# A change to a kernel

A Trainium2 kernel in raw Bass. Each change is traced through the code before it is run; then its result is given, and at the end why.

## The inputs

From the reference program:

~~~python
D_MODEL = 1024
BATCH = 1
SEQ = 1024
DEPTH = 2
DEC_BATCH = 8
DEC_SEQ = 8
PAST_LEN = 512
PAGE_SIZE = 128
N_META = 16
BLOCK = 128
N_EVEN = (DEPTH + 1) // 2
N_ODD = DEPTH // 2
H_A = 8
DH_A = 64
W_A = H_A * DH_A
SB_BIAS_LO = 5.0
SB_BIAS_HI = 9.0
H_B = 8
DH_B = 64
W_B = H_B * DH_B
R_DECAY = 64
R_ICLR = 64
R_GATE = 128
B_COLS = 3 * W_B + R_DECAY + R_ICLR + R_GATE
AB_COLS = 3 * W_A + B_COLS
H_C = 4
DK_C = 128
DV_C = 256
QK_C = H_C * DK_C
V_C = H_C * DV_C
CONV_W = 4
C_COLS = 2 * QK_C + V_C + 2 * H_C + V_C
D_FF = math.ceil(8 * D_MODEL / 3 / 256) * 256
RMS_EPS = 1e-6
GN_EPS = 64e-5
kernel_name = 'sb_rwkv7_mlstm_hybrid_step'
~~~

The reference program's inputs, by name, type and shape:

~~~text
x_prompt: float32 [1, 1024, 1024]
x_sample: float32 [8, 8, 1024]
cache_k: float32 [1, 40, 128, 8, 64]
cache_v: float32 [1, 40, 128, 8, 64]
page_table: int32 [8, 4]
state_wkv: float32 [1, 8, 8, 64, 64]
state_shift: float32 [1, 8, 1792]
state_mlstm_c: float32 [1, 8, 4, 128, 256]
state_mlstm_n: float32 [1, 8, 4, 128]
state_mlstm_m: float32 [1, 8, 4]
state_conv: float32 [1, 8, 3, 1024]
meta_tokens: float32 [16, 1024]
g_mix_pre: float32 [2, 1024]
g_mix_post: float32 [2, 1024]
g_ffn_pre: float32 [2, 1024]
g_ffn_post: float32 [2, 1024]
w_in_ab: float32 [1, 1024, 3328]
w_out_ab: float32 [1, 1024, 1024]
sb_bias: float32 [1, 8]
rwkv_mu: float32 [1, 1792]
rwkv_w0: float32 [1, 512]
rwkv_w_decay_up: float32 [1, 64, 512]
rwkv_a0: float32 [1, 512]
rwkv_w_iclr_up: float32 [1, 64, 512]
rwkv_w_gate_up: float32 [1, 128, 512]
rwkv_k_k: float32 [1, 512]
rwkv_k_a: float32 [1, 512]
rwkv_r_k: float32 [1, 512]
rwkv_ln_w: float32 [1, 512]
rwkv_ln_b: float32 [1, 512]
w_in_c: float32 [1, 1024, 3080]
conv_w: float32 [1, 4, 1024]
conv_b: float32 [1, 1024]
mlstm_b_i: float32 [1, 4]
mlstm_b_f: float32 [1, 4]
mlstm_norm_w: float32 [1, 1024]
w_out_c: float32 [1, 1024, 1024]
w_ffn_gate: float32 [2, 1024, 2816]
w_ffn_up: float32 [2, 1024, 2816]
w_ffn_down: float32 [2, 2816, 1024]
~~~

## The kernel

This version passes the check below. Parts that the changes do not touch are left out, as marked.

~~~python
from contextlib import ExitStack
from itertools import accumulate
from math import exp
import concourse.bass as bass
from concourse import mybir
ALU = mybir.AluOpType
ACT = mybir.ActivationFunctionType
F32 = mybir.dt.float32
F32R = mybir.dt.float32r
I32 = mybir.dt.int32
ds = bass.ds
P = 128
# ... lines 13 to 17 left out
TS = NSEQ * LSEQ
T = TP + TS
NCH = 3
# ... lines 21 to 35 left out
class Stage:
# ... lines 37 to 53 left out
    def sb(self, name, shape, dt=F32):
        return self.ctx.enter_context(self.nc.sbuf_tensor(f"{self.name}_{name}", shape, dt))
# ... lines 56 to 79 left out
CONSTANTS = ("ident", "neg_tri", "earlier", "up_to", "later_row", "ones", "neg_ones", "pair_ones")
SAMPLE_CONSTANTS = ("same_seq", "same_seq_earlier", "same_seq_up_to", "same_seq_later_row")
GAINS = ("g_mix_pre", "g_mix_post", "g_ffn_pre", "g_ffn_post")
def load_tokens(nc, c, a, xT, gains, rstd, shift_in, first_weights):
    built = [
        ("ident", 0.0, 1.0, ALU.not_equal, 1, -1),
# ... lines 86 to 92 left out
    with Stage(nc, "load") as s:
        x_in, shift_src = s.sb("x_in", [P, N, D_MODEL]), s.sb("shift_src", [NSEQ, B_TILES * P])
        sq, ysum, eps = s.sb("sq", [P, 2, KT, P]), s.sb("ysum", [P, T]), s.sb("eps", [P, 1])
        ps = s.ctx.enter_context(nc.psum_tensor("load_ps", [P, 3, KT, P], F32))
        sum_ps = s.ctx.enter_context(nc.psum_tensor("load_sum_ps", [P, 512], F32))
# ... lines 98 to 102 left out
        halved, added, summed, log_done, rstd_done = (s.sem(k) for k in ("halved", "added", "summed", "log_done", "rstd_done"))
# ... lines 104 to 148 left out
        def _(pe):
            def total(ch):
                pe.wait_ge(added, LAST_OF[ch] + 1)
                if ch:
                    pe.wait_ge(log_done, ch)
                pe.matmul(sum_ps[:, 0:CW], c["ones"][:, :], ysum[:, chunk(ch)], start=True, stop=True).then_inc(summed, 1)
            pe.wait_ge(made, 1)
            for n, (_, rows) in enumerate(TILES):
# ... lines 157 to 160 left out
                for k in range(KT):
                    mm = pe.transpose(ps[:, n % 3, k, 0:rows], x_in[0:rows, n, k * P:k * P + P], c["ident"][0:rows, 0:rows])
# ... lines 163 to 168 left out
            for k in range(B_TILES):
                mm = pe.transpose(shift_turns[:, k, :], shift_src[:, k * P:k * P + P], c["ident"][0:NSEQ, 0:NSEQ])
# ... lines 171 to 173 left out
        def _(act):
            def root(ch):
                at = rstd[:, chunk(ch)]
                act.wait_ge(summed, ch + 1)
                act.activation(at, sum_ps[:, 0:CW], ACT.Ln, bias=eps[:, 0:1], scale=1.0 / D_MODEL).then_inc(log_done, 1)
                act.wait_ge(log_done, ch + 1)
# ... lines 180 to 236 left out
class Sums:
    def __init__(self, s, c, ysum, rstd, banks, by=None):
# ... lines 239 to 241 left out
        self.weighed, self.log_done, self.exp_done, self.rstd_done = (s.sem(n) for n in
# ... lines 243 to 250 left out
    def on_act(self, act):
        act.wait_ge(self.eps_set, 1)
        for ch in range(NCH):
            at = self.rstd[:, chunk(ch)]
            if self.by is None:
                act.wait_ge(self.summed, ch + 1)
                act.activation(at, self.banks(ch), ACT.Ln, bias=self.eps[:, 0:1], scale=1.0 / D_MODEL
                               ).then_inc(self.log_done, 1)
                act.wait_ge(self.log_done, ch + 1)
                act.activation(at, at, ACT.Exp, scale=-0.5).then_inc(self.rstd_done, 1)
            else:
                act.wait_ge(self.weighed, 2 * ch + 2)
                t = self.by[:, ch, :]
                act.activation(t, t, ACT.Ln, bias=self.eps[:, 0:1], scale=1.0 / D_MODEL).then_inc(self.log_done, 1)
                act.wait_ge(self.log_done, ch + 1)
# ... lines 266 to 278 left out
class Added:
# ... lines 280 to 282 left out
    def enter(self, s, c, banks):
# ... lines 284 to 287 left out
        self.summed, self.log_done, self.rstd_done = s.sem("x_summed"), s.sem("x_log"), s.sem("x_rstd")
# ... lines 289 to 300 left out
    def on_act(self, act, between):
# ... lines 302 to 304 left out
        def root(ch):
            at = self.rstd[:, chunk(ch)]
            act.wait_ge(self.summed, ch + 1)
            act.activation(at, self.banks[ch % 2], ACT.Ln, bias=self.eps[:, 0:1], scale=1.0 / D_MODEL).then_inc(self.log_done, 1)
            act.wait_ge(self.log_done, ch + 1)
# ... lines 310 to 343 left out
            if 1 <= n <= len(self.order):
                add(n - 1)
            if n >= LAG:
                low(n - LAG)
            between(n)
    def sum_on_tensor(self, pe, ch, k):
        at, bank = self.y[:, k, chunk(ch)], self.banks[ch % 2]
        if ch == 1:
            pe.wait_ge(self.sq_added, KT - 1)
        if ch == 2:
            pe.wait_ge(self.log_done, 1)
            pe.wait_ge(self.sq_done, ch * KT + k + 1 - self.begin)
        last = ch == 1 or k == KT - 1
# ... lines 357 to 362 stand in the diff
    pe.matmul(out, w_hi, x_hi, start=first, stop=False)
    pe.matmul(out, w_hi, x_lo, start=False, stop=False)
    return pe.matmul(out, w_lo, x_hi, start=False, stop=last)
def project_qkv(nc, name, c, x, ahead, w, store, edge, conv_w, conv_b, conv_state, conv_in):
    n, n_conv = (QK_TILES + V_TILES) // 2, QK_TILES // 2
    PAD = CONV_W - 1
    SEQ_W = PAD + LSEQ
    W = PAD + TP + NSEQ * SEQ_W
    CONV = W - PAD
    CONV_ROWS = NSEQ * PAD
    with Stage(nc, name) as s:
        w_raw = [ahead.raw, s.sb("w_raw", [P, KT, P])]
        w_hi, w_lo = s.sb("w_hi", [P, 2, KT, P], F32R), s.sb("w_lo", [P, 2, KT, P], F32R)
# ... lines 376 to 378 left out
        ps = s.ctx.enter_context(nc.psum_tensor(f"{name}_ps", [P, 2, 3, 512], F32))
        sum_ps = s.ctx.enter_context(nc.psum_tensor(f"{name}_sum_ps", [P, 512], F32))
# ... lines 381 to 389 left out
        x.enter(s, c, (sum_ps[:, 0:CW], conv_ps[:, 0:CW]))
# ... lines 391 to 507 left out
        def _(pe):
# ... lines 509 to 516 left out
                        mm = three_passes(pe, ps[:, p, ch, 0:CW], w_hi[:, p, k, :], w_lo[:, p, k, :],
                                          hi[:, k, chunk(ch)], lo[:, k, chunk(ch)], k == 0, k == KT - 1)
                    mm.then_inc(unit_done[p], 1)
            for p in range(2):
                pe.sem_inc(unit_done[p], 1)
            def first_unit(p, ch, k):
                if ch == 0 and k == 0:
                    pe.wait_ge(lo_done[p], 2)
                if p == 0 and ch * KT + k >= x.begin:
                    pe.wait_ge(x.lo_done, ch * KT + k + 1 - x.begin)
                mm = three_passes(pe, ps[:, p, ch, 0:CW], w_hi[:, p, k, :], w_lo[:, p, k, :],
                                  hi[:, k, chunk(ch)], lo[:, k, chunk(ch)], k == 0, k == KT - 1)
                if k == KT - 1:
# ... lines 530 to 535 stand in the diff
            for ch in (1, 2):
                for k in range(KT):
                    if ch == 2 and k == 3:
                        x.sum_on_tensor(pe, 1, 0)
                    for p in range(2):
                        first_unit(p, ch, k)
                    if ch == 2 and k >= 4:
                        x.sum_on_tensor(pe, 2, k - 4)
            for k in range(4, KT):
                x.sum_on_tensor(pe, 2, k)
            pe.wait_ge(x.log_done, 2)
            pe.wait_ge(rows_in, 16)
            for u in range(QK_TILES):
                mm = pe.transpose(conv_ps[:, u * CONV_ROWS:(u + 1) * CONV_ROWS], conv_rows[:, u * P:u * P + P],
                                  c["ident"][0:CONV_ROWS, 0:CONV_ROWS])
            mm.then_inc(conv_turned, 1)
            for i in range(1, n_conv + 1):
                for p in range(2):
                    unit(i, p, None if i == 1 else i * 4 + 1)
# ... lines 555 to 560 stand in the diff
            for p in range(2):
                pool.sem_inc(saved[p], 1)
            for i in range(n_conv):
                for p in range(2):
                    pool.wait_ge(silu_done[p], i * 2 + 2)
                    u = 2 * i + p
                    pool.dma_start(store[u * P:u * P + P, :], out_sb[:, p, 0:T]).then_inc(stored[p], 16)
                    pool.wait_ge(stored[p], i * 16 + 16)
                    pool.sem_inc(saved[p], 1)
            for i in range(n_conv, n):
                for p in range(2):
                    pool.wait_ge(copied[p], (i - n_conv) * 3 + (n_conv * 4 + 4))
                    u = 2 * i + p
# ... lines 574 to 582 left out
def heads_and_ffn(nc, name, c, hi, lo, ahead, w_out, xT, rstd, post, pre, w_gate, w_up, w_down, mix, post2, pre2, due,
# ... lines 584 to 587 left out
    with Stage(nc, name) as s:
        w_raw = [ahead.raw, s.sb("w_raw", [P, KT, P])]
        w_hi, w_lo = s.sb("w_hi", [P, RING, KT, P], F32R), s.sb("w_lo", [P, RING, KT, P], F32R)
        sums_at = next_address(nc)
        sums = s.sb("sums", [P, 4, KT // 2, P])
        last_hi, last_lo = (nc.alloc_sbuf_tensor_at(f"{name}_last_{x}", [P, KT, P], F32R, offset=sums_at + n * 4 * KT * P)
# ... lines 594 to 597 left out
        ps = s.ctx.enter_context(nc.psum_tensor(f"{name}_ps", [P, 8, 512], F32))
# ... lines 599 to 1367 left out
        def _(pe):
# ... lines 1369 to 1447 left out
            def product(slot, name, bank, first):
                for k in range(HALF):
                    x_hi, x_lo = FORMS[name](k)
                    out, w = ps[:, bank, 0:CW], [part[:, k, :] for part in op_slot(slot)]
# ... lines 1452 to 1489 left out
            def paired_down(j):
# ... lines 1491 to 1499 left out
                        pe.wait_ge(pair_gate, j * UNITS + UNITS)
                    half(d // NCH, d % NCH, 0)
                for d in range(AHEAD):
                    k, ch = d // NCH, d % NCH
                    if d == 0:
                        pe.wait_ge(pair_h_lo, j * UNITS + (NCH + 2 + 3))
                    if d == 2:
                        pe.wait_ge(pair_h_lo, j * UNITS + (2 * NCH + 3))
                    half(k, ch, 1).then_inc(down_mm, 1)
                for d in range(AHEAD, DOWN):
                    k, ch = d // NCH, d % NCH
                    pe.wait_ge(down_added, j * DOWN + (DOWN + bank_before[d] + 1 + 2))
                    if d == HALF * NCH:
# ... lines 1513 to 1518 stand in the diff
                    sum_x(0)
            def last_unit(m, ch):
                u = UNITS + (NCH + ch)
                pe.wait_ge(w_lo_done[m], ROUNDS + 2)
                pe.wait_ge(h_done if m % 2 else gate_scaled, u + 1)
                for k in range(KT):
                    mm = three_passes(pe, ps[:, 3 * (m % 2) + ch, 0:CW], w_hi[:, m % RING, k, :], w_lo[:, m % RING, k, :],
                                      hi[:, k, chunk(ch)], lo[:, k, chunk(ch)], k == 0, k == KT - 1)
                    if m == 2 and ch == 2 and k == 6:
                        sum_y(NCH)
                mm.then_inc(up_mm if m % 2 else gate_mm, 1)
            def last_down(ch):
# ... lines 1531 to 1572 left out
                gate_or_up(0, m)
            pe.wait_ge(x_log, NCH)
            down(0)
            with pe.Fori(0, PAIRED) as j:
                for t in range(2):
                    pair_of_tiles(j, t)
                paired_down(j)
            for m in range(2):
                gate_or_up(LAST, m)
            for gated, down_of in ((0, None), (1, 0), (2, 1), (None, 2)):
                if gated is not None:
                    for m in (2, 3):
                        last_unit(m, gated)
# ... lines 1586 to 1591 stand in the diff
        ps = s.ctx.enter_context(nc.psum_tensor("store_ps", [P, 8, 512], F32))
        scaled, added = s.sem("scaled"), s.sem("added")
        turned, copied, stored = s.sem("turned"), s.sem("copied"), s.sems("stored", 2)
        block = s.block()
        dst = [o["y_prompt"][0, P * j:P * j + P, :] for j in range(SEQ // P)] \
            + [o["y_sample"].rearrange("s t d -> (s t) d")]
        order = [(ch, k) for ch in range(NCH) for k in range(KT)][begin:]
        @block.vector
        def _(dve):
            for n in range(len(order) + 1):
                if n < len(order):
                    ch, k = order[n]
                    at = y[:, k, chunk(ch)]
# ... lines 1605 to 1612 left out
        def _(pe):
            ready = 0
            for n, (at, rows) in enumerate(TILES[1:]):
# ... lines 1616 to 1620 left out
                for half in range(2):
# ... lines 1622 to 1624 left out
                    for k in range(4):
                        t = pe.transpose(ps[0:rows, u % 8, k * P:k * P + P], xT[:, 4 * half + k, at:at + rows],
                                         c["ident"][:, :])
# ... lines 1628 to 1646 left out
def features_to_rows(nc, name, c, src, n, rows, pieces):
    with Stage(nc, name) as s:
        out = s.sb("out", [rows, n * P])
        ps = s.ctx.enter_context(nc.psum_tensor(f"{name}_ps", [P, n, P], F32))
# ... lines 1651 to 1653 left out
        def _(pe):
            for k in range(n):
                pe.transpose(ps[0:rows, k, :], src[:, k, :], c["ident"][:, :]).then_inc(turned, 1)
# ... lines 1657 to 1675 left out
def project_and_prepare(nc, c, a, o, x, xT, x_dram, qk_out, prep, edge, shift_in, carry, mix, first):
# ... lines 1677 to 1705 left out
    with Stage(nc, "ab") as s:
# ... lines 1707 to 1719 left out
        ps = s.ctx.enter_context(nc.psum_tensor("ab_ps", [P, 2, 3, 512], F32))
        extra = s.ctx.enter_context(nc.psum_tensor("prep_ps", [P, 2, 512], F32))
# ... lines 1722 to 1796 left out
        def _(pe):
# ... lines 1798 to 1802 left out
            def small_product(i, name, w, moving):
                ch, bank = int(name[-1]), bank_of[name]
                pe.matmul(extra[:, bank, in_bank], w, moving[:, chunk(ch)], start=True, stop=True).then_inc(pe_done, 1)
            def turn(name, src):
                q, bank = int(name[-1]), bank_of[name]
                for k, (at, rows) in enumerate((full[0:4], full[4:8], (TILES[0], TILES[-1]))[q]):
                    mm = pe.transpose(extra[0:rows, bank, k * P:k * P + P], src[:, at:at + rows], c["ident"][:, :])
# ... lines 1810 to 1819 left out
            def extra_product(i, name):
# ... lines 1821 to 1834 left out
                    if ch == 0:
                        pe.wait_ge(act_done, ACTS("kk_sq", i))
                    small_product(i, name, c["pair_ones"][:, :], norm)
                elif what == "bonus":
                    if ch == 0:
                        pe.wait_ge(dve_done, DVE("rk", i))
                    small_product(i, name, c["pair_ones"][:, :], tmp)
                elif what == "kT":
                    if ch == 0:
                        pe.wait_ge(copied[1], (nth(i, 3) + 1) * 3)
                    turn(name, out_sb[:, 1, :])
                else:
                    if ch == 0:
# ... lines 1848 to 1853 stand in the diff
                    if k == 0:
                        pe.wait_ge(lo_done[slot], 1)
                    for ch in range(NCH):
                        mm = three_passes(pe, ps[:, slot, ch, in_bank], w_hi[:, slot, k, :], w_lo[:, slot, k, :],
                                          hi[:, k, chunk(ch)], lo[:, k, chunk(ch)], k == 0, k == KT - 1)
                        if k == KT - 1:
                            mm.then_inc(unit_done[slot], 1)
            with pe.Fori(0, NPAIR) as i:
                for j in range(6):
                    u, slot = nth(i, j), j % 2
                    pe.wait_ge(lo_done[slot], u + 1)
                    pe.wait_ge(copied[slot], u * 3)
                    for ch in range(NCH):
# ... lines 1867 to 1872 stand in the diff
                ins.then_inc(act_done, 1)
            def split(u, slot):
                act.wait_ge(raw_in[slot], (u + 1) * 16)
                act.wait_ge(unit_done[slot], u * 3)
                act.activation(w_hi[:, slot, :, :], w_raw[:, slot, :, :], ACT.Copy).then_inc(hi_done[slot], 1)
            def copy_out(u, slot, ch):
                act.wait_ge(unit_done[slot], u * 3 + (ch + 1))
                act.activation(out_sb[:, slot, chunk(ch)], ps[:, slot, ch, in_bank], ACT.Copy).then_inc(copied[slot], 1)
            def copy_edge(u, slot, at):
                act.wait_ge(copied[slot], (u + 1) * 3)
                act.activation(edge[:, at, :], out_sb[:, slot, ends].rearrange("p (b t) -> p b t", t=LSEQ)[:, :, LSEQ - 1:],
                               ACT.Copy).then_inc(edge_done, 1)
            def first_split(slot):
                act.wait_ge(raw_in[slot], 16)
                act.activation(w_hi[:, slot, :, :], w_raw[:, slot, :, :], ACT.Copy).then_inc(hi_done[slot], 1)
            def evict(i, name, dst, func, **more):
                act.wait_ge(pe_done, PE(name, i))
                step(act.activation(dst[:, chunk(int(name[-1]))], extra[:, bank_of[name], in_bank], func, **more))
            def tokens(i, name, dst):
                q, bank = int(name[-1]), bank_of[name]
                act.wait_ge(pe_done, PE(name, i))
                if q < 2:
                    step(act.activation(dst[:, 4 * q:4 * q + 4, :], extra[:, bank, :].rearrange("r (k n) -> r k n", n=P),
                                        ACT.Copy))
                else:
                    for k, rows in ((0, N_META), (1, TS)):
                        step(act.activation(dst[0:rows, 8 + k, :], extra[0:rows, bank, k * P:k * P + P], ACT.Copy))
# ... lines 1900 to 1960 left out
        def _(dve):
# ... lines 1962 to 1995 left out
            with dve.Fori(0, NPAIR) as i:
# ... lines 1997 to 2034 left out
                for ch in range(NCH):
                    dve.wait_ge(pe_done, PE(f"norm{ch}", i))
                    step(dve.tensor_scalar(be_ka[:, 0, chunk(ch)], extra[:, bank_of[f"norm{ch}"], in_bank], 1e-24, None, ALU.max))
# ... lines 2038 to 2053 left out
                for ch in range(NCH):
                    dve.wait_ge(pe_done, PE(f"bonus{ch}", i))
                    step(dve.tensor_tensor(g2[:, :, chunk(ch)], extra[:, 1:2, in_bank], raw[:, 2:3, chunk(ch)], ALU.mult))
# ... lines 2057 to 2059 left out
class FirstPair:
    def __init__(self, nc, ctx, prep):
        self.prep = prep
        self.al_ro, self.be_ka, self.v_feat = (
            ctx.enter_context(nc.sbuf_tensor(f"ahead_{name}", shape, F32))
# ... lines 2065 to 2072 left out
def attention_sample(nc, c, proj, v_new, cache_k, cache_v, page_table, bias, mix, block_drams, ahead,
                     edge, shift_prompt, shift_sample):
    W = NSEQ * NH * LSEQ
    with Stage(nc, "atts") as s:
# ... lines 2077 to 2089 left out
        z_ps = s.ctx.enter_context(nc.psum_tensor("atts_z_ps", [P, 2, W], F32))
        sum_ps = s.ctx.enter_context(nc.psum_tensor("atts_sum_ps", [P, W], F32))
# ... lines 2092 to 2104 left out
        z_mm, z_scaled, z_capped, exp_done, log_done, sp_max = (
            s.sem(n) for n in ("z_mm", "z_scaled", "z_capped", "exp_done", "log_done", "sp_max"))
# ... lines 2107 to 2158 left out
        def _(pe):
            def sums(n, keys, later_too):
# ... lines 2161 to 2165 left out
                mm = pe.matmul(sum_ps[0:keys, :], c["neg_tri"][0:keys, 0:keys], soft[0:keys, :], start=True,
                               stop=not later_too)
                if later_too:
                    pe.wait_ge(later_done, n)
                    mm = pe.matmul(sum_ps[0:keys, :], c["neg_ones"][:, 0:keys], later[:, :], start=False, stop=True)
                mm.then_inc(sums_mm, 1)
            def edges(part):
                if part:
                    pe.wait_ge(edges_copied, part)
                for u in range(EDGES[part]):
                    mm = pe.transpose(shift_ps[0:NSEQ + 1, u, :], edge[:, part * EDGES[0] + u, :], c["ident"][:, :])
                mm.then_inc(edges_turned, 1)
            def scores(n):
# ... lines 2179 to 2181 left out
                for b in range(NSEQ + 1):
                    if b < NSEQ:
# ... lines 2184 to 2186 left out
                        for hp in range(NPAIR):
                            mm = pe.transpose(t_ps[:, b % 2, hp, :], k_page[:, slot, b, hp * P:hp * P + P],
                                              c["ident"][:, :])
                        mm.then_inc(turned, 1)
                    if b:
                        pe.wait_ge(kT_done, i * (2 * NSEQ) + ((slot + 2) * NSEQ + b))
                        for hp in range(NPAIR):
                            at, of = (b - 1) // 2 * WIN, (hp * NSEQ + b - 1) * WIN
                            mm = pe.matmul(z_ps[:, 0, at:at + WIN], kT[:, (b - 1) % 2, hp, :], q_flat[:, of:of + WIN],
                                           start=b % 2 == 1 and hp == 0, stop=b % 2 == 0 and hp == NPAIR - 1,
                                           skip_group_check=True)
                mm.then_inc(z_mm, 1)
            def values(n):
                i, slot = n // 2, n % 2
                pe.wait_ge(att_done, n + 2)
                for b in range(NSEQ):
                    pe.wait_ge(v_in[slot][b], i * 16 + 16)
                    for hp in range(NPAIR):
                        of = (b * NPAIR + hp) * P
                        mm = pe.matmul(out_ps[:, hp, :, :, :], v_page[:, slot, b, hp * P:hp * P + P], w_flat[:, of:of + P],
                                       start=False, stop=False, skip_group_check=True)
# ... lines 2208 to 2213 stand in the diff
                mm = pe.matmul(z_ps[0:TS, 1, :].rearrange("k (b c) -> k b c", b=NSEQ)[:, :, hp * 16:hp * 16 + 16],
                               k_new[:, hp, :], q_diag[:, hp, :, :, :].rearrange("p b h t -> p b (h t)"),
                               start=True, stop=True)
            mm.then_inc(z_mm, 1)
# ... lines 2218 to 2223 stand in the diff
                               w[0:TS, :].rearrange("k (b c) -> k b c", b=NSEQ)[:, :, hp * 16:hp * 16 + 16],
# ... lines 2225 to 2235 stand in the diff
                zk, ek = z[0:keys, :], e[0:keys, :]
                dve.wait_ge(z_mm, n + 1)
                dve.scalar_tensor_tensor(out=zk, in0=z_ps[0:keys, bank, :], scalar=DH ** -0.5,
                                         in1=bias_row[0:keys, :, :, :].rearrange("p b h t -> p (b h t)"),
                                         op0=ALU.mult, op1=ALU.add).then_inc(z_scaled, 1)
                dve.wait_ge(z_scaled, n + 1)
                dve.tensor_scalar(ek, zk, Z_CAP, None, ALU.min).then_inc(z_capped, 1)
                dve.wait_ge(log_done, n + 1)
                dve.tensor_tensor(soft[0:keys, :], zk, ek, ALU.max).then_inc(sp_max, 1)
            def log_weight(n, keys):
                dve.wait_ge(sums_mm, n + 1)
                dve.wait_ge(pv_mm, n + 1)
                dve.tensor_tensor(w[0:keys, :], sum_ps[0:keys, :], z[0:keys, :], ALU.add).then_inc(w_done, 1)
# ... lines 2249 to 2297 left out
        def _(act):
            load_exp_ln(nc, act)
            act.sem_inc(kT_done, 2 * NSEQ)
            def softplus(n, keys):
# ... lines 2302 to 2304 left out
                act.activation(e[0:keys, :], e[0:keys, :], ACT.Ln, bias=1.0).then_inc(log_done, 1)
# ... lines 2306 to 2375 left out
def attention_and_rwkv(nc, c, a, o, qk_in, v_tokens, bias, early, out_ahead, carry, mix, strict_d, t_d, u_d):
# ... lines 2377 to 2433 left out
    G = 256
# ... lines 2435 to 2528 left out
    with Stage(nc, "mixers") as s:
# ... lines 2530 to 2551 left out
        ps = s.ctx.enter_context(nc.psum_tensor("rwkv_ps", [P, 5, 512], F32))
        B_M, B_D, B_N, B_X = 0, 2, 2, 4
# ... lines 2554 to 2562 left out
        att = s.ctx.enter_context(nc.psum_tensor("attp_ps", [P, 3, 2, G], F32))
        Z, LOG, O = 0, 1, 2
        in_bank = slice(0, CW)
        bias_in, q_loaded, k_loaded, v_loaded = s.sem("bias_in"), s.sems("q_loaded", 2), s.sems("k_loaded", 2), s.sems("v_loaded", 2)
        z_mm, z_scaled, z_capped, exp_done, log_done = (s.sem(n) for n in
                                                        ("z_mm", "z_scaled", "z_capped", "exp_done", "log_done"))
# ... lines 2569 to 2705 left out
        def _(pool):
# ... lines 2707 to 2709 left out
            pool.tensor_copy(unit[:, :], c["ident"][:, :]).then_inc(keys_zero, 1)
# ... lines 2711 to 2750 left out
        def _(pe):
# ... lines 2752 to 2762 left out
            def gather(g):
# ... lines 2764 to 2769 left out
                for q, (N, hh) in enumerate(problems[g]):
# ... lines 2771 to 2774 left out
                    pe.matmul(ps[0:L, B_M + q, BE_RO * P:BE_RO * P + L], bk(N)[pair(hh), 0, col_of[N]],
                              ar(N)[pair(hh), 1, col_of[N]], start=True, stop=True)
                    mm = pe.matmul(ps[0:L, B_M + q, KA_AL * P:KA_AL * P + 2 * P]
# ... lines 2778 to 2798 left out
                                           bk(N)[pair(hh), 0, col_of[N]], start=True, stop=True)
                    mm.then_inc(pe_done, 1)
            def tokens(g):
                for k, N in enumerate(groups[g]):
                    L = rows_of[N]
                    pe.wait_ge(dve_done, DVE(f"m{g}.{k}"))
                    small_tile(L)
                    for x, src in enumerate((bk(N)[:, 0, :], bk(N)[:, 1, :], v_feat[:, pair_of(N) % 2, :])):
                        mm = pe.transpose(ps[0:L, B_M + k, x * P:x * P + P], src[:, col_of[N]], c["ident"][:, :])
                    mm.then_inc(pe_done, 1)
            def half_products(g, l):
                slot = g % 2
# ... lines 2811 to 2816 stand in the diff
                        pe.wait_ge(dve_done, DVE(f"tu{g}.{l - 1}.{h}"))
                    for q in (2 * h, 2 * h + 1):
                        to = slice((q % 2) * QUAD, (q % 2 + 1) * QUAD)
                        if l == LEVELS[-1]:
                            mm = pe.matmul(ps[QUADS[0], B_M + h, to], nn[QUADS[1], slot, q, QUADS[0]],
                                           tu[QUADS[1], slot, q, 1, QUADS[1]], start=True, stop=True)
                            continue
                        for of in QUADS:
                            mm = pe.matmul(ps[of, B_M + h, to], nn[of, slot, q, of], tu[of, slot, q, 1, of],
                                           start=True, stop=True)
                    mm.then_inc(pe_done, 1)
            def increments(g, l):
# ... lines 2829 to 2920 left out
            def rwkv_steps():
                last_use = []
                for item in r_steps:
# ... lines 2924 to 2955 left out
                    elif kind == "st_in":
# ... lines 2957 to 2959 left out
                        for b in range(4):
                            mm = pe.transpose(post_ps[:, b * P:b * P + P], state_sq[:, 4 * k + b, :], c["ident"][:, :])
                        mm.then_inc(pe_done, 1)
                        last_use = [(DVE, f"st_in{i}.{k}")]
                    elif kind == "state_out":
# ... lines 2965 to 2968 left out
                        pe.transpose(post_ps[:, 0:P], state[:, :], c["ident"][:, :]).then_inc(pe_done, 1)
                        last_use = [(ACTS, f"state_out{i}.1")]
                    elif kind == "states_out":
# ... lines 2972 to 2975 left out
                        for b in range(4):
                            mm = pe.transpose(post_ps[:, b * P:b * P + P], states[:, 4 * k + b, :], c["ident"][:, :])
# ... lines 2978 to 2989 left out
            def scores(n):
# ... lines 2991 to 3007 left out
                for hh in range(2):
                    mm = pe.matmul(att[0:keys, Z, hh, lo:width], k_in[:, hh, k0:k0 + keys],
                                   q_in[:, i % 2, q0 + lo:q0 + width], start=True, stop=not diag, skip_group_check=True)
                    if diag:
                        mm = pe.matmul(att[0:keys, Z, hh, lo:lo + keys], unit[0:keys, 0:keys],
                                       not_earlier[0:keys, 0:keys], start=False, stop=True, skip_group_check=True)
                mm.then_inc(z_mm, 1)
            def sums(n):
# ... lines 3016 to 3022 left out
                pe.matmul(att[0:keys, LOG, :, lo:width], neg_tri[0:keys, 0:keys], keep_hi[0:keys, n % 2, :, lo:width],
                          start=first[n], stop=False, skip_group_check=True)
                mm = pe.matmul(att[0:keys, LOG, :, lo:width], neg_tri[0:keys, 0:keys], keep_lo[0:keys, n % 2, :, lo:width],
                               start=False, stop=True, skip_group_check=True)
                mm.then_inc(later_mm, 1)
            def rest(n):
                keys, lo, width, k0 = shape(n)
                pe.wait_ge(w_done, n + 1)
                pe.matmul(att[:, LOG, :, lo:width], neg_rest[:, :], keep_hi[:, n % 2, :, lo:width], start=False, stop=False,
                          skip_group_check=True)
                pe.matmul(att[:, LOG, :, lo:width], neg_rest[:, :], keep_lo[:, n % 2, :, lo:width], start=False, stop=False,
                          skip_group_check=True).then_inc(rest_mm, 1)
            def values(n):
# ... lines 3036 to 3046 left out
                for hh in range(2):
                    mm = pe.matmul(att[pair(hh), O, 0, lo:width], v_in[0:keys, kt, hh, :],
                                   w[0:keys, n % 2, hh, lo:width], start=first[n], stop=last, skip_group_check=True)
                mm.then_inc(pv_mm, 1)
            def attention_steps():
                for t, part in s_steps:
                    if part == 0 and t < NS:
                        scores(t)
                    if part == 1 and 0 <= t - 3 < NS and not steps[t - 3][6]:
                        rest(t - 3)
                    if part == 1 and 0 <= t - 4 < NS:
                        values(t - 4)
                    if part == 2 and 0 <= t - 2 < NS:
                        sums(t - 2)
# ... lines 3061 to 3066 stand in the diff
                ins.then_inc(act_done, 1)
            act.sem_inc(act_done, 1)
            load_exp_ln(nc, act)
            act.wait_ge(bias_in, 16)
            def rwkv_steps():
                for item in r_steps:
                    kind = item[0]
                    if kind == "tokens":
                        g = item[1]
                        slot = g % 2
                        for k, N in enumerate(groups[g]):
                            L = rows_of[N]
# ... lines 3079 to 3081 left out
                            step(act.activation(tok[0:L, slot, k, :, :],
                                                ps[0:L, B_M + k, 0:3 * P].rearrange("t (x f) -> t x f", x=3), ACT.Copy))
# ... lines 3084 to 3128 left out
            def attention_steps():
                for t, part in s_steps:
                    if part == 0 and t < NS:
# ... lines 3132 to 3135 left out
                        for hh in range(2):
                            head = 2 * steps[t][0] + hh
                            act.activation(zs[0:keys, t % 3, hh, lo:width], att[0:keys, Z, hh, lo:width], ACT.Identity,
                                           scale=DH ** -0.5, bias=bias8[0:keys, head:head + 1]).then_inc(z_scaled, 1)
                    if part == 1 and t < NS:
# ... lines 3141 to 3145 left out
                        act.activation(x, x, ACT.Ln, bias=1.0).then_inc(log_done, 1)
# ... lines 3147 to 3165 left out
        def _(dve):
            def step(ins):
                ins.then_inc(dve_done, 1)
            def gather(g):
# ... lines 3170 to 3172 left out
                for q, (N, hh) in enumerate(problems[g]):
                    L, m = rows_of[N], s_masks if is_sample(N) else masks
                    dve.wait_ge(pe_done, PE(f"m{g}.{q}"))
                    step(dve.tensor_tensor(masked[0:L, slot, q, :, 0:L],
                                           ps[0:L, B_M + q, 0:3 * P].rearrange("s (x t) -> s x t", x=3)[:, :, 0:L],
# ... lines 3178 to 3190 left out
            def off_diagonal(g, l):
                for k, N in enumerate(groups[g]):
                    dve.wait_ge(pe_done, PE(f"p{g}.{l}.{k}"))
                    of = ps[:, B_M + k, 0:2 * QUAD].rearrange("t (q s) -> t q s", q=2)
# ... lines 3195 to 3310 left out
            def attention_steps():
                for t, part in s_steps:
                    if part == 0 and 0 <= t - 5 < NS and steps[t - 5][6]:
# ... lines 3314 to 3316 left out
                        dve.tensor_copy(mix[:, i, q0:q0 + width], att[:, O, 0, 0:width]).then_inc(out_done, 1)
# ... lines 3318 to 3335 left out
                    if part == 1 and 0 <= n < NS:
                        keys, lo, width, k0 = shape(n)
                        dve.wait_ge(log_done, n + 1)
# ... lines 3339 to 3341 left out
                    if part == 2 and 0 <= n < NS:
# ... lines 3343 to 3346 left out
                        dve.tensor_tensor(w[0:keys, n % 2, :, lo:width], att[0:keys, LOG, :, lo:width],
# ... lines 3348 to 3357 left out
def project_og_and_gates(nc, c, x, w_og, og_out, w, b_i, b_f, m_in, o, cols, rows, ends, mix, edge,
# ... lines 3359 to 3361 left out
    W = CONV_W - 1
# ... lines 3363 to 3370 left out
    with Stage(nc, "og") as s:
# ... lines 3372 to 3382 left out
        ps = s.ctx.enter_context(nc.psum_tensor("og_ps", [P, 2, 3, 512], F32))
        extra = s.ctx.enter_context(nc.psum_tensor("gates_ps", [P, 2, 512], F32))
# ... lines 3385 to 3393 left out
        n_turned, n_copied, gated = s.sem("n_turned"), s.sem("n_copied"), s.sems("gated", 2)
# ... lines 3395 to 3445 left out
        def _(pe):
            def unit(u):
                i, p = units[u]
                pe.wait_ge(w_lo_done[p], i + 1)
                if i:
                    pe.wait_ge(copied[p], i * 3)
                for ch in range(NCH):
                    for k in range(KT):
                        mm = three_passes(pe, ps[:, p, ch, 0:CW], w_hi[:, p, k, :], w_lo[:, p, k, :],
                                          hi[:, k, chunk(ch)], lo[:, k, chunk(ch)], k == 0, k == KT - 1)
                    mm.then_inc(unit_done[p], 1)
            def gates(ch):
                for k in range(KT):
# ... lines 3459 to 3464 stand in the diff
                    mm = pe.transpose(extra[0:EDGE_ROWS, half, k * P:k * P + P],
                                      edge[:, 4 * half + k, :, :].rearrange("p b t -> p (b t)"), c["ident"][:, :])
                mm.then_inc(edge_turned, 1)
            unit(1)
            pe.wait_ge(dve_done, DVE("w_lo"))
            for ch in range(2):
                pe.wait_ge(edge_copied, ch + 1)
                gates(ch)
            unit(2)
            pe.wait_ge(x_done, 2)
            gates(2)
            unit(3)
            pe.wait_ge(rows_in, 16)
            pe.wait_ge(x_done, 4)
            pe.transpose(extra[:, 1, 0:NSEQ * HC], n_rows[:, :], c["ident"][0:NSEQ * HC, 0:NSEQ * HC]).then_inc(n_turned, 1)
            for u in range(4, V_TILES - 1):
                unit(u)
            pe.wait_ge(x_done, 2 * NCH)
            pe.wait_ge(dve_done, DVE("scaled_end"))
            pe.wait_ge(floor_exp, 1)
            for n, (at, L) in enumerate(TILES):
                for k, src in enumerate((x_i, w_end, m_t)):
                    mm = pe.transpose(extra[0:L, 0, (k * len(TILES) + n) * HC:(k * len(TILES) + n + 1) * HC],
# ... lines 3488 to 3493 stand in the diff
                i, p = units[u]
                act.wait_ge(raw_in[p], (i + 1) * 16)
                if i:
                    act.wait_ge(unit_done[p], i * 3)
                act.activation(w_hi[:, p, :, :], w_raw[:, p, :, :], ACT.Copy).then_inc(w_hi_done[p], 1)
            def gate(u):
                i, p = units[u]
                act.wait_ge(copied[p], (i + 1) * 3)
                act.activation(out_sb[:, p, :], out_sb[:, p, :], ACT.Sigmoid).then_inc(gated[p], 1)
            split(0)
            split(1)
            act.wait_ge(dve_done, DVE("w_raw1"))
            act.activation(g_hi[:, :, :], g_all[:, :, :], ACT.Copy).then_inc(g_hi_done, 1)
            split(2)
            for half in range(2):
                act.wait_ge(edge_turned, half + 1)
                act.activation(edge_out[:, 4 * half:4 * half + 4, :],
                               extra[0:EDGE_ROWS, half, :].rearrange("r (k n) -> r k n", n=P), ACT.Copy
# ... lines 3512 to 3524 left out
            act.activation(n_in[:, 0, :], extra[:, 1, 0:NSEQ * HC], ACT.Copy).then_inc(n_copied, 1)
# ... lines 3526 to 3538 left out
        def _(dve):
# ... lines 3540 to 3552 left out
            def gate_inputs(ch):
                dve.wait_ge(gate_mm, ch + 1)
                for dst, at in ((x_i, SQ), (x_f, SF)):
                    dve.tensor_tensor(dst[:, chunk(ch)], extra[at:at + HC, ch % 2, 0:CW], x.rstd[at:at + HC, chunk(ch)],
# ... lines 3557 to 3631 left out
            v = extra[:, 0, 0:3 * len(TILES) * HC].rearrange("t (x n h) -> t x n h", x=3, h=HC)
# ... lines 3633 to 3636 left out
def mlstm(nc, c, qk, vd, og, norm_w, c_in, n_in, cols, rows_d, ends_d, n_out, o, out_ahead, mix):
# ... lines 3638 to 3651 left out
    B_S, B_TOK, B_O, B_U, B_TURN = 0, 2, 4, 6, 7
    def update_bank(b):
        return (B_U, B_O + LAST % 2, B_O + SAMPLE % 2)[b % 3]
# ... lines 3655 to 3716 left out
    with Stage(nc, "mlstm") as s:
# ... lines 3718 to 3733 left out
        ps = s.ctx.enter_context(nc.psum_tensor("mlstm_ps", [P, 8, 512], F32))
# ... lines 3735 to 3860 left out
        def _(pe):
            def prep(i, n):
                L, cn, bank, at = rows_of[n], col_of[n], B_TOK + n % 2, i % 2
# ... lines 3864 to 3876 left out
                for x, src in enumerate((v[:, 0, :], v[:, 1, :], qk_act[:, at, 1, :])):
                    mm = pe.transpose(ps[0:L, bank, x * P:x * P + P], src[:, cn], c["ident"][:, :])
# ... lines 3879 to 3881 left out
                    part_waits(pe, parted)
                elif i:
                    pe.wait_ge(dve_done, DVE(f"{i - 1}.s{N - 2 + n}"))
                    part_waits(pe, parted)
                pe.matmul(ps[0:L, B_S + n % 2, 0:L], qk_act[:, at, 1, cn], qk_act[:, at, 0, cn], start=True, stop=True
                          ).then_inc(pe_done, 1)
            def main(i, n):
                slot, L, cn, at = n % 2, rows_of[n], col_of[n], i % 2
                out = ps[0:L, B_O + slot, 0:VX]
                pe.wait_ge(dve_done, DVE(f"{i}.s{n}"))
                pe.wait_ge(act_done, ACTS(f"{i}.k{n}"))
                if n >= 2:
                    pe.wait_ge(act_done, ACTS(f"{i}.h{n - 2}"))
# ... lines 3895 to 3900 stand in the diff
                    part_waits(pe, parted)
                    pe.wait_ge(*decays_done(i))
                part_waits(pe, parted)
                pe.matmul(out, st[0:L, slot, 0:L], vx[0:L, slot, :], start=True, stop=False)
                if n != SAMPLE:
                    pe.wait_ge(dve_done, DVE(f"{i}.c{n - 1}" if n else f"{i}.zero_state"))
                    pe.matmul(out, q_int[:, at, cn], cx[:, at, :], start=False, stop=True).then_inc(pe_done, 1)
                    pe.matmul(ps[:, B_U, 0:VX], kw[0:L, slot, :], vx[0:L, slot, :], start=True, stop=True
                              ).then_inc(pe_done, 1)
                    return
                pe.wait_ge(c_loaded[at], (i // 2 + 1) * 16)
                pe.wait_ge(dve_done, DVE(f"{i}.q_seq"))
                for b in range(NSEQ):
# ... lines 3914 to 3923 left out
                    else:
                        pe.wait_ge(dve_done, DVE(f"{i}.c{n}.{b - 3}"))
                    pe.matmul(ps[:, update_bank(b), 0:VX], k_seq[:, b, :], vx[0:L, slot, :], start=True, stop=True
                              ).then_inc(pe_done, 1)
            def turn(i, g, x):
                last = before(i, g, x)
                if last:
                    pe.wait_ge(dve_done, out_done(*last))
                pe.wait_ge(act_done, ACTS(f"{i}.hn{GROUPS[g][-1]}"))
                part_waits(pe, parted)
                for k, n in enumerate(GROUPS[g]):
                    L = rows_of[n]
                    mm = pe.transpose(ps[:, turn_bank(i, g, x), k * P:k * P + L], h_of(i, n)[0:L, x * P:x * P + P],
# ... lines 3937 to 3942 stand in the diff
                    prep(i, at[0])
                elif kind == "main":
                    main(i, at[0])
                elif kind == "turn":
                    turn(i, *at)
        @block.scalar
        def _(act):
            def step(ins):
                ins.then_inc(act_done, 1)
            def exponentials(i):
                at = i % 2
                if i:
                    act.wait_ge(pool_done, POOL_OPS * i - 1)
# ... lines 3956 to 3960 left out
            def prep(i, n):
                slot, L, bank = n % 2, rows_of[n], B_TOK + n % 2
# ... lines 3963 to 3967 left out
                step(act.activation(vx[0:L, slot, 0:DV], ps[0:L, bank, 0:DV], ACT.Copy))
# ... lines 3969 to 3972 left out
                step(act.activation(kw[0:L, slot, :], ps[0:L, bank, DV:DV + DK], ACT.Copy, scale=cols[0:L, 1, n, i:i + 1]))
# ... lines 3974 to 4009 left out
        def _(dve):
# ... lines 4011 to 4044 left out
            def main(i, n):
# ... lines 4046 to 4054 left out
                else:
                    dve.wait_ge(pe_done, PE(f"{i}.u{n}"))
                    dve.wait_ge(dve_done, DVE(f"{i}.c{n - 1}" if n else f"{i}.zero_state"))
                    step(dve.scalar_tensor_tensor(out=cx[:, at, :], in0=cx[:, at, :], scalar=dec[:, i, n:n + 1],
                                                  in1=ps[:, B_U, 0:VX], op0=ALU.mult, op1=ALU.add))
# ... lines 4060 to 4125 left out
                    main(i, at[0])
                elif kind == "root":
                    root(i, at[0])
                elif kind == "turn":
                    turn(i, *at)
                elif kind == "end":
                    end(i)
def program(nc, a, o):
    dram = lambda name, shape: nc.dram_tensor(name, shape, F32).ap()
    qk_ab, prep = dram("qk_ab", [2 * NPAIR * P, T]), dram("rwkv_prep", [NPAIR * 6 * P, T])
    block_drams = [dram(n, [4, P * P + P]) for n in ("rwkv_strict", "rwkv_t", "rwkv_u")]
    rows_d, ends_d = dram("gate_rows_b", [HC, 2, T]), dram("gate_ends_b", [HC, N_ENDS])
    qkv, og = dram("qkv_proj", [(QK_TILES + V_TILES) * P, T]), dram("og_proj", [V_TILES * P, T])
# ... lines 4139 to 4145 stand in the diff
            return gains[:, 2 * GAINS.index(name) + layer, :]
        out_raw = sb(whole, "out_w_first", [P, KT, P])
        out_ahead = [FirstTile(nc, f"out{layer}", out_raw, a[w][0]) for layer, w in enumerate(("w_out_ab", "w_out_c"))]
        x_dram = dram("x_saved", [D_MODEL, T]).rearrange("(k p) t -> p k t", p=P)
        parts_dram = dram("parts_saved", [P, 2, KT // 2, CW])
        def parts(ctx, name):
            return sb(ctx, f"{name}_hi", [P, KT, T], F32R), sb(ctx, f"{name}_lo", [P, KT, T], F32R)
        def output_and_ffn(layer, hi, lo, w_out, xT, rstd, pre2, due, next_tile=None, move=None):
            heads_and_ffn(nc, f"ffn{layer}", c, hi, lo, out_ahead[layer], w_out, xT, rstd, gain("g_mix_post", layer),
                          gain("g_ffn_pre", layer), a["w_ffn_gate"][layer], a["w_ffn_up"][layer],
                          a["w_ffn_down"][layer], mix, gain("g_ffn_post", layer), pre2, due, next_tile, move, x_dram,
                          parts_dram, x_forms)
        with ExitStack() as layer:
# ... lines 4159 to 4174 left out
        xT_at = next_address(nc)
        xT = sb(whole, "xT", [P, KT, T])
        x_forms = nc.alloc_sbuf_tensor_at("x_forms", [P, KT, T], F32R, offset=xT_at)
        rstd = sb(whole, "rstd", [P, T])
# ... lines 4179 to 4233 left out
~~~

## The check

Each version is built for the chip and then run in the instruction-level simulator with its race detector on. The run must end, and the outputs must be finite and agree with the reference within bounds. A version can fail by a data race, a semaphore race, a deadlock, NaN or inf, wrong values, a read of memory that it has not written, or a refusal by the build. The simulator fills memory that was never written with NaN and refuses most reads of bytes that still belong to an earlier tile.

## Change 1, to the kernel above

~~~diff
--- before.py
+++ after.py
@@ -357,6 +357,9 @@
         mm = pe.matmul(bank, self.c["ones"][:, :], at, start=k == 0, stop=last)
         if last:
             mm.then_inc(self.summed, 1)
+def idle_products(pe, c, bank, n):
+    for _ in range(n):
+        pe.matmul(bank, c["ident"][:, :], c["steady"][:, :], start=True, stop=True)
 def next_address(nc):
     return -(-nc.sbuf_base // 32) * 32
 def three_passes(pe, out, w_hi, w_lo, x_hi, x_lo, first, last):
@@ -530,6 +533,7 @@
                     mm.then_inc(unit_done[p], 1)
             for k in range(KT):
                 x.sum_on_tensor(pe, 0, k)
+            idle_products(pe, c, ps[:, 0, 0, :], 3)
             for p in range(2):
                 for k in range(KT):
                     first_unit(p, 0, k)
@@ -555,6 +559,8 @@
             with pe.Fori(n_conv + 1, n) as i:
                 for p in range(2):
                     unit(i, p, (i - n_conv) * 3 + (n_conv * 4 + 1))
+            pe.wait_ge(x.log_done, NCH)
+            idle_products(pe, c, sum_ps[:, :], 5)
         @block.gpsimd
         def _(pool):
             x.on_pool(pool)
@@ -1513,6 +1519,7 @@
                         pe.wait_ge(op_lo, j * OPS + 20)
                     half(k, ch, 0)
                     half(k, ch, 1).then_inc(down_mm, 1)
+            idle_products(pe, c, ps[:, 7, :], 1)
             for n in range(UNITS_OUT):
                 out_unit(n)
                 if n == 2 * KT + 2:
@@ -1586,6 +1593,7 @@
                 if down_of is not None:
                     last_down(down_of)
             sum_y(5)
+            idle_products(pe, c, ps[:, 0, :], 4)
 def store_added(nc, c, xT, y, rstd, post, o, begin):
     with Stage(nc, "store") as s:
         y_out = s.sb("y_out", [P, 2, D_MODEL])
@@ -1848,6 +1856,7 @@
                         pe.wait_ge(copied[0], (nth(i, 4) + 1) * 3)
                     turn(name, out_sb[:, 0, :])
             pe.sem_inc(pe_done, 1)
+            idle_products(pe, c, ps[:, 0, 0, :], 6)
             for k in range(KT):
                 pe.wait_ge(x.lo_done, k + 1)
                 for slot in range(2):
@@ -1867,6 +1876,7 @@
                         unit_chunk(u, slot, ch)
                         for name in EXTRAS[j][ch]:
                             extra_product(i, name)
+            idle_products(pe, c, ps[:, 0, 0, :], 6)
         @block.scalar
         def _(act):
             def step(ins):
@@ -2208,6 +2218,7 @@
                 mm.then_inc(pv_mm, 1)
             pe.sem_inc(pv_mm, 1)
             edges(0)
+            idle_products(pe, c, z_ps[:, 1, :], 5)
             pe.wait_ge(inputs, 64)
             pe.wait_ge(q_set, 2)
             for hp in range(NPAIR):
@@ -2218,6 +2229,7 @@
             pe.wait_ge(q_padded, 2)
             scores(0)
             sums(0, TS, False)
+            idle_products(pe, c, z_ps[:, 1, :], 2)
             pe.wait_ge(att_masked, NH)
             for hp in range(NPAIR):
                 mm = pe.matmul(out_ps[:, hp, :, :, :], v_sb[:, hp * P:hp * P + P],
@@ -2225,11 +2237,13 @@
                                start=hp == 0, stop=False, skip_group_check=True)
             mm.then_inc(pv_mm, 1)
             edges(1)
+            idle_products(pe, c, z_ps[:, 1, :], 4)
             for n in range(N_PAGES):
                 sums(n + 1, P, True)
                 if n + 1 < N_PAGES:
                     scores(n + 1)
                 values(n)
+            idle_products(pe, c, z_ps[:, 1, :], 3)
         @block.vector
         def _(dve):
             def weights(n, keys, bank):
@@ -2811,6 +2825,8 @@
                 for h, N in enumerate(groups[g]):
                     if l == LEVELS[0]:
                         pe.wait_ge(dve_done, DVE(f"m{g}.{len(problems[g]) - 1}"))
+                        if g == 0:
+                            idle_products(pe, c, ps[:, B_M, :], 5)
                         pe.wait_ge(tu_in, 32 * (g + 1))
                         pe.wait_ge(act_done, ACTS(f"tok{N}"))
                     else:
@@ -3061,6 +3077,7 @@
                     yield
             pe.sem_inc(pe_done, 1)
             weave(plan, rwkv_steps(), attention_steps())
+            idle_products(pe, c, att[:, LOG, :, :].rearrange("p x n -> p (x n)"), 5)
         @block.scalar
         def _(act):
             def step(ins):
@@ -3459,6 +3476,7 @@
                     mm = three_passes(pe, extra[0:64, ch % 2, 0:CW], g_hi[:, k, :], g_lo[:, k, :], hi[:, k, chunk(ch)],
                                       lo[:, k, chunk(ch)], k == 0, k == KT - 1)
                 mm.then_inc(gate_mm, 1)
+            idle_products(pe, c, ps[:, 0, 0, :], 6)
             unit(0)
             for half in range(2):
                 for k in range(4):
@@ -3488,6 +3506,8 @@
                                       src[:, at:at + L], c["ident"][0:HC, 0:HC])
             mm.then_inc(turned, 1)
             unit(V_TILES - 1)
+            pe.wait_ge(n_copied, 1)
+            idle_products(pe, c, extra[:, 1, :], 4)
         @block.scalar
         def _(act):
             def split(u):
@@ -3895,6 +3915,8 @@
                 elif i:
                     pe.wait_ge(dve_done, DVE(f"{i - 1}.c{SAMPLE}.{NSEQ - 1}"))
                 if i == 0 and n in (0, 5):
+                    if n == 0:
+                        idle_products(pe, c, ps[:, B_U, :], 2)
                     part_waits(pe, parted)
                     pe.wait_ge(first_done, 6 if n == 0 else FIRST_OPS)
                 elif n == 0:
@@ -3937,6 +3959,7 @@
                                       c["ident"][0:L, 0:L])
                 mm.then_inc(pe_done, 1)
             pe.sem_inc(pe_done, 1)
+            idle_products(pe, c, ps[:, B_U, :], 7)
             pe.wait_ge(once, 6)
             for kind, i, *at in order:
                 if kind == "prep":
@@ -4139,7 +4162,9 @@
     with ExitStack() as whole:
         def sb(ctx, name, shape, dt=F32):
             return ctx.enter_context(nc.sbuf_tensor(name, shape, dt))
+        constants_at = next_address(nc)
         c = {n: sb(whole, n, [P, P]) for n in CONSTANTS} | {n: sb(whole, n, [TS, TS]) for n in SAMPLE_CONSTANTS}
+        c["steady"] = nc.alloc_sbuf_tensor_at("steady", [P, 4 * P], F32, offset=constants_at)
         mix = sb(whole, "mix", [P, KT, T])
         gains = sb(whole, "gains", [P, 2 * len(GAINS), KT])
         def gain(name, layer):
~~~

### Trace

**Step 1, inventory.**
- `idle_products`: n fp32 matmuls, `ident` stationary, `steady` moving, 512 columns out, no semaphore.
- `project_qkv` start: 3 into `ps[:, 0, 0, :]`. End: wait `x.log_done >= 3`, then 5 into `sum_ps`.
- `heads_and_ffn`: 1 into bank 7 before `out_unit`; 4 into bank 0 after `sum_y(5)`.
- `project_and_prepare`: 6 into `ps[:, 0, 0, :]` before the first units, 6 after the `Fori`.
- `attention_sample`: 5, 2, 4 and 3 into `z_ps[:, 1, :]`.
- `half_products`: 5 into `ps[:, B_M, :]` when `g == 0` and `l == LEVELS[0]`, inside the loop over h. After `weave`: 5 into the `LOG` bank.
- `project_og_and_gates`: 6 into `ps[:, 0, 0, :]`; at the end wait `n_copied >= 1`, 4 into `extra[:, 1, :]`.
- `mlstm`: 7 into `B_U` at the start, 2 in `main(0, 0)`.
- `program`: `steady`, [P, 512] F32 at `constants_at`, over the first constants.

**Step 2, the operand `steady`.** `constants_at` is the next 32-byte address, then eight [P, P] fp32 tensors of 512 bytes per partition follow. `steady` covers 2048 bytes: `ident`, `neg_tri`, `earlier`, `up_to`. These are finite constants built in the load stage under `made`. All idle calls stand in later stages. Both operands are fp32 in SBUF, K = 128, output 512 fp32 = one 2 KiB bank, which is the limit the Trainium skill gives in its PSUM page. The alias takes no new space. Legal.

**Step 3, `project_qkv`.** At the start bank 0 of `ps` has no reader yet, and `first_unit` at k == 0 begins with `start=True`, which overwrites. At the end `sum_ps` is `banks[0]`, used by chunks 0 and 2. `act.activation(at, self.banks[ch % 2], ACT.Ln ...).then_inc(self.log_done, 1)` counts 1, 2, 3, so waiting for 3 covers the chunk 2 read. The bank is free by the printed lines.

**Step 4, `heads_and_ffn`.** Bank 7 is written before any unit of this stage. For the final four, `last_unit(2, 0)` writes bank 3*0+0 = 0, and the down product of that chunk needs the gated result, which follows the read of the bank. The banks of `last_down` and `sum_y` are left out; bank 0 stays undecided here.

**Step 5, `project_and_prepare`.** The first six precede every unit. For the last six the question is whether ScalarE still copies slot 0. Its last unit is j = 4 of the last pair. The extra product reading `out_sb[:, 0, :]` waits `copied[0] >= (nth(i, 4) + 1) * 3` with the same i, and it runs inside that iteration, so all three chunks have been copied before the `Fori` ends. The j = 5 unit uses slot 1, other banks. That wait orders the access.

**Step 6, `attention_sample`.** W = 8*8*8 = 512, so `z_ps[:, 1, :]` is one bank. The first five precede the new-key products, which use `start=True`. Before the next two, `sums(0, ...)` reads `soft`, whose producer increments `sp_max` after VectorE has waited on `z_scaled`, and `z_scaled` comes from the instruction that reads `z_ps`. The wait line inside `sums` is left out, but its operand depends on it. `scores` for pages writes bank 0 only, so bank 1 has no later reader.

**Step 7, `half_products`, before the token wait.** The lines in order are:
`pe.wait_ge(dve_done, DVE(f"m{g}.{len(problems[g]) - 1}"))`, then the idle products into `ps[:, B_M, :]`, then `pe.wait_ge(tu_in, 32 * (g + 1))`, then `pe.wait_ge(act_done, ACTS(f"tok{N}"))`.
Who last wrote bank `B_M` = 0? `gather(0)` wrote problem 0, read by VectorE as `m0.0`. Then `tokens(0)` waits `m0.0` and transposes into `ps[0:L, B_M + 0, 0:384]`. ScalarE reads exactly that: `act.activation(tok[0:L, slot, k, :, :], ps[0:L, B_M + k, 0:3 * P]...)`.
Must `tokens(0)` come earlier on the tensor queue? The wait for `tok{N}` would otherwise never be met, since ScalarE needs those transposes. So it does.
Does the `m0` wait cover ScalarE's read? It counts VectorE's masking steps, which depend on `gather`, not on the token copy. The only printed line that orders the copy is the `tok{N}` wait, now below the five idle products. If this branch runs, then by the printed lines TensorE at h = 0 may write columns 0 to 511 of bank 0 while ScalarE reads columns 0 to 383, or before it reads. The Trainium skill's PSUM page says the hardware does not arbitrate such a pair and raises a collision.

**Step 8, the same hunk at h = 1.** The branch tests `g == 0` but not h, while the bank is always `B_M`. If `groups[0]` has two tiles (its definition is left out; four problem blocks per group suggest it) and the branch runs, h = 0 writes level results to bank 0 and increments `pe_done`. At h = 1 the `m0` wait would then be already met, and five more products with `start=True` would overwrite all of bank 0. No wait on the reader of the h = 0 product stands between. A consumer such as `off_diagonal` reads `ps[:, B_M + k, 0:2 * QUAD]` on VectorE after only `pe_done`. Such a second unordered pair could leave wrong numbers too.

**Step 9, could an unseen wait close step 7?** `rwkv_steps` and the plan are partly left out, and attention waits are woven in. The `tok{N}` wait exists as the guard for this bank's reuse, and the new write stands above it. An incidental earlier `act_done` wait is possible but not printed. It would also have to cover step 8, whose pair is with the h = 0 reader.

**Step 10, the remaining places.** After `weave`, `LOG` was last read by VectorE for `w`; `values` waits for that `w` before its matmul, so the bank is free. In `project_og_and_gates` the start is fresh; at the end bank 1 of `extra` was last read by the `n_in` copy, covered by `n_copied >= 1`, with the gate and edge reads before it under the `x_done` and edge waits. In `mlstm`, `B_U` = 6 is untouched until `main(0, 0)` writes it by `start=True`, so 7 and 2 precede any reader.

**Step 11, forecast.** The first fault expected is in the mixers stage: idle products on bank `B_M` unordered with ScalarE's token copy, and again with the reader of the h = 0 level products. The detector looks at ordering, so it should report a race before any value is compared. The undecided bank 0 at the end of `heads_and_ffn` would be of the same kind, but comes later than the mixers within layer 0. A data race is expected.

Verdict before the run: it fails with a data race (chance of passing: 7 in 100).

### Result

The version read memory that it had not written, or went out of bounds.

~~~text
RuntimeError: Attempt to read data for sbuf tensor steady_49 (id: 18) accessed memory that's potentially conflicting with
  - ident (line 4164, 
~~~

## Trying a fix

The message, cut after the line number of `ident`, refuses a read through `steady`: its bytes still belong to `ident`, allocated at line 4164. `alloc_sbuf_tensor_at("steady", [P, 4 * P], F32, offset=constants_at)` covers 4 * 128 * 4 = 2048 bytes per partition, those of the first four constants. They were written under their own names and nothing is written through `steady`, so the first idle product reads another tensor's bytes. A repair needs a moving operand read through its writer's tensor. Four 128-column products on `ident` fill the bank without new space or a fill. No other added alias is printed. Steps 7 and 8 gave as likely a separate fault behind this one: in the printed lines, products on `B_M` stand above the `tok{N}` wait and repeat at h = 1; that is changed too.

~~~diff
--- before.py
+++ after.py
@@ -360,5 +360,6 @@
 def idle_products(pe, c, bank, n):
     for _ in range(n):
-        pe.matmul(bank, c["ident"][:, :], c["steady"][:, :], start=True, stop=True)
+        for k in range(4):
+            pe.matmul(bank[:, k * P:k * P + P], c["ident"][:, :], c["ident"][:, :], start=True, stop=True)
 def next_address(nc):
     return -(-nc.sbuf_base // 32) * 32
@@ -2826,5 +2827,6 @@
                     if l == LEVELS[0]:
                         pe.wait_ge(dve_done, DVE(f"m{g}.{len(problems[g]) - 1}"))
-                        if g == 0:
+                        if g == 0 and h == 0:
+                            pe.wait_ge(act_done, ACTS(f"tok{N}"))
                             idle_products(pe, c, ps[:, B_M, :], 5)
                         pe.wait_ge(tu_in, 32 * (g + 1))
@@ -4163,7 +4165,5 @@
         def sb(ctx, name, shape, dt=F32):
             return ctx.enter_context(nc.sbuf_tensor(name, shape, dt))
-        constants_at = next_address(nc)
         c = {n: sb(whole, n, [P, P]) for n in CONSTANTS} | {n: sb(whole, n, [TS, TS]) for n in SAMPLE_CONSTANTS}
-        c["steady"] = nc.alloc_sbuf_tensor_at("steady", [P, 4 * P], F32, offset=constants_at)
         mix = sb(whole, "mix", [P, KT, T])
         gains = sb(whole, "gains", [P, 2 * len(GAINS), KT])
~~~

`ident` is complete before the later stages and is read under its own name, so the refusal goes. Each idle call still covers 512 columns, and no count changes. In the mixers, if that branch runs, the added wait puts ScalarE's token copy before the writes, and h = 0 alone keeps them off finished level products; the same wait already stood a few lines below, so no deadlock is added. The remaining risk is bank 0 after `sum_y(5)`, whose last reader is not printed. Chance of passing: 77 in 100.

The patched version passed the check.

The run confirms that reading `ident` under its own name cures the refusal; it was not run on a chip. "no count changes" holds for semaphores only: each idle matmul is now four. The mixers edit was not tested alone. Calling steps 7 and 8 "a separate fault" guesses at left-out lines, so its wait may be more order than needed. If that branch runs, it gives up the products at h = 1 and any overlap with the token copy.

## Why change 1 failed

The deciding rule comes from the stated check: the simulator refuses most reads of bytes that still belong to another tensor. Equal addresses do not give equal ownership, so a second tensor laid over live constants has to be written under its own name before products like these read it. Before the change the constants had no second name: the printed products and transposes read each one through the tensor under which it was built.

On a chip (not run) this read would do no harm by the code: the bytes are finite constants built earlier, and the products only fill banks. Only the checker objects to it.

The trace in hindsight. Step 2 went wrong. It saw that `steady` overlies four constants, argued that "These are finite constants built in the load stage" and closed with "The alias takes no new space. Legal." It took valid values at an address for ownership of it. The diff showed `alloc_sbuf_tensor_at` over live tensors with no write under the new name, and the check says that the simulator refuses most reads of bytes still belonging to an earlier tile.

Steps 7 and 8 became the forecast of step 11, a data race, with too much certainty. The failing run named another fault, and the patched version moved those products in the same patch, so no run shown decides whether a left-out wait already covered the token copy. Step 8 also rested on an assumed second tile in `groups[0]` and on `off_diagonal` as a possible reader, neither confirmed by a printed line for this level.

To carry over. When a change places a new SBUF tensor by address over tensors still in use, check that its bytes are written under its own name before it is read; for most reads, valid values written through the old names do not satisfy this simulator, whereas a read through the tensor that was written does.
